# A change to a kernel

A Trainium2 kernel in Tile. Each change is traced through the code before it is run; then its result is given, and at the end why.

## The inputs

From the reference program:

~~~python
D_MODEL = 1024
BATCH = 1
SEQ = 256
DEPTH = 2
N_META = 16
CONV_GROUPS = 8
CONV_GROUP_DIM = 64
D_CONV = CONV_GROUPS * CONV_GROUP_DIM
CONV_WIDTH = 3
MLA_HEADS = 8
QK_NOPE = 64
QK_ROPE = 32
V_HEAD = 64
Q_LORA = 256
KV_LORA = 128
D_MLA = MLA_HEADS * V_HEAD
ROPE_BASE = 10000.0
Q_BLOCK = 128
NEG_INF = -1e30
D_FF = 2816
N_BRANCH = 2
ALPHA = (2 * DEPTH) ** 0.25
BETA = (8 * DEPTH) ** -0.25
LN_EPS = 1e-5
RMS_EPS = 1e-6
IN_SPLITS = (D_CONV, D_CONV, D_CONV, Q_LORA, KV_LORA, QK_ROPE, D_MODEL, D_MODEL)
D_IN = sum(IN_SPLITS)
CHUNK = 64
N_BRANCH_2 = 3
POOL_GROUPS = 4
POOL_GW = 128
POOL_W = POOL_GROUPS * POOL_GW
POOL_WINDOWS = (2, 4, 8, 16)
ML_HEADS = 4
ML_DH = 128
ML_W = ML_HEADS * ML_DH
CONV_W = 4
FOX_HEADS = 8
FOX_DH = 64
FOX_W = FOX_HEADS * FOX_DH
N_EXPERTS = 8
TOP_K = 2
D_FF_EXPERT = 3584
MOE_BLOCK = 128
NORM_EPS = 1e-6
IN_SIZES = (POOL_W, ML_W, ML_W, ML_W, ML_W, ML_HEADS, ML_HEADS, FOX_W, FOX_W, FOX_W, FOX_HEADS, N_BRANCH_2 * D_MODEL)
def setup_inputs(seed=0):
    out = dict(first_inputs(seed))
    for name, value in second_inputs(seed + 1).items():
        if name != "x":
            out[name + "_2"] = value
    return out
def setup_inputs(seed=0):
    import zlib
    import numpy as np
    out = dict(_drawn_inputs(seed))
    spreads = {}
    factors = {'mix_b_gate': 8.0,
     'q_norm_g': 8.0,
     'kv_norm_g': 6.786,
     'ml_b_i_2': 64.0,
     'moe_b_router_2': 3.671}
    for name, (base, spread) in spreads.items():
        noise = np.random.default_rng([zlib.crc32(name.encode()), seed]).standard_normal(out[name].shape)
        drawn = base * np.exp(spread * noise) if base else spread * noise
        out[name] = __import__('jax').numpy.asarray(drawn.astype(out[name].dtype))
    for name, factor in factors.items():
        out[name] = (out[name] * factor).astype(out[name].dtype)
    return out
~~~

## The kernel

This version passes the check below. Parts that the changes do not touch are left out, as marked.

~~~python
from contextlib import ExitStack
import numpy as np
import concourse.bass as bass
import concourse.tile as tile
from concourse import mybir
from concourse._compat import with_exitstack
F32 = mybir.dt.float32
F32R = mybir.dt.float32r
BF16 = mybir.dt.bfloat16
U32 = mybir.dt.uint32
I32 = mybir.dt.int32
AF = mybir.ActivationFunctionType
OP = mybir.AluOpType
AX = mybir.AxisListType
D = 1024
SEQ = 256
META = 16
TF = SEQ + META
TA = TF + 2
L = 2
KD = D // 128
D_FF = 2816
MF = D_FF // 128
ALPHA = (2 * L) ** 0.25
LN_EPS = 1e-5
RMS_EPS = 1e-6
HEADS = 8
MLA_SCALE = 96 ** -0.5
FOX_SCALE = 64 ** -0.5
ML_SCALE = 128 ** -0.5
NEG = -1e30
N_EXP = 8
FIRST = 3
FE = 3584
NFE = FE // 512
MFE = FE // 128
EARLY = (5, 12, 20, 27, 35, 44, 54, 64)
POOL_WINDOWS = (2, 4, 8, 16)
P_LNG, P_LNB, P_BG, P_CW, P_QN, P_KN = 0, 24, 48, 64, 76, 78
P1 = 79
Q_MIX, Q_PS, Q_CW, Q_MN, Q_FFN, Q_B16 = 0, 8, 12, 44, 48, 56
P2 = 72
P2_0 = L * P1
P_FIN = P2_0 + L * P2
P_BR = P_FIN + 8
NPV = P_BR + 8
C_ID, C_TRI, C_STR, C_ROPE, C_RC, C_IOTA, C_I8, C_RK = 0, 128, 256, 384, 656, 720, 976, 984
NCV = 1256
@with_exitstack
def model(ctx, tc, a, out, stop=None):
    nc = tc.nc
    def pool(name, bufs, space=None):
        kw = {} if space is None else {"space": space}
        return ctx.enter_context(tc.tile_pool(name=name, bufs=bufs, **kw))
    cpool = pool("const", 1)
    wpool = pool("wts", 1)
    hpool = pool("hid", 1)
    ps = pool("ps", 4, bass.MemoryType.PSUM)
    cst = cpool.tile([128, NCV], F32, name="cst")
    pv = cpool.tile([128, NPV], F32, name="pv")
    ones = cpool.tile([128, 128], F32, name="ones")
    onesd = cpool.tile([128, 128], F32, name="onesd")
    identb = cpool.tile([128, 128], BF16, name="identb")
    mqkb = cpool.tile([128, 128], BF16, name="mqkb")
    mstb = cpool.tile([128, 128], BF16, name="mstb")
    selb = cpool.tile([96, 8], BF16, name="selb")
# ... lines 67 to 69 left out
    h = hpool.tile([128, KD, TF], F32, tag="h", name="h0")
    cnt = [0]
    def nm(s):
        cnt[0] += 1
        return f"{s}{cnt[0]}"
    def par(c, rows=slice(0, 128)):
        return pv[rows, c:c + 1]
    def psum(tag="mm"):
        return ps.tile([128, 512], F32, tag=tag, name=nm(tag), bufs={"mm": 3, "at": 3, "ov": 2}[tag])
    TMP = {"t": 6, "fx": 4, "cv": 4, "cw": 2, "sg": 2, "d": 2, "pp": 3}
    BASE = ("t", "fx", "sq", "aq", "ax", "r", "mr", "wgb")
    phase = [None]
    def tmp(n=TF, dt=F32, tag="t", bufs=None):
        bufs = TMP[tag] if bufs is None else bufs
        return (tpool if tag in BASE else phase[0]).tile([128, n], dt, tag=tag, name=nm(tag), bufs=bufs)
    def split(dh, dl, src):
        nc.scalar.copy(dh, src)
        nc.vector.tensor_sub(dl, src, dh.bitcast(F32))
    def parts_of(raw):
        w = tuple(wpool.tile([128, 1024], F32R, tag=t, name=nm(t), bufs=5)[:, :raw.shape[1]] for t in ("wh", "wl"))
        with ExitStack() as st:
            if behind and behind[0] > 0:
                behind[0] -= 1
            elif behind:
                for i in behind[1:]:
                    st.enter_context(tc.issue_after(i))
                behind.clear()
            split(w[0], w[1], raw)
        return w
    behind = []
    raws = [wpool] * 3
    def load_parts(src):
        n = 1
        for d in src.shape[1:]:
            n *= d
        raws.append(raws.pop(0))
        raw = raws[-1].tile([128, 2048], F32, tag="raw", name=nm("raw"), bufs=raws.count(raws[-1]))
        dst = raw[:, :n]
        if len(src.shape) == 3:
            dst = dst.rearrange("p (a b) -> p a b", b=src.shape[2])
        nc.sync.dma_start(dst, src)
        return [parts_of(raw[:, c:min(c + 1024, n)]) for c in range(0, n, 1024)]
    class Stream:
        def __init__(self, src, early={}):
            self.src, self.at, self.parts, self.early = src, -1, None, early
        def slot(self, i):
            if i // 2 != self.at:
                self.at = i // 2
                e = self.early.get(self.at)
                self.parts = load_parts(self.src[self.at]) if e is None else [parts_of(t) for t in e]
            return self.parts[i % 2]
        def tile(self, i):
            c = slice(i % 8 * 128, i % 8 * 128 + 128)
            return tuple(w[:, c] for w in self.slot(i // 8))
    def linear(o, ws, i, x, nk):
        for k in range(nk):
            mm3(o, ws.tile(i + k), x(k), k == 0, k == nk - 1)
        return o
    def mm3(o, w, x, start, stop):
        nc.tensor.matmul(o, w[0], x[0], start=start, stop=False)
        nc.tensor.matmul(o, w[0], x[1], start=False, stop=False)
        nc.tensor.matmul(o, w[1], x[0], start=False, stop=stop)
    def mm3r(o, x, w, start, stop):
        nc.tensor.matmul(o, x[0], w[0], start=start, stop=False)
        nc.tensor.matmul(o, x[1], w[0], start=False, stop=False)
        nc.tensor.matmul(o, x[0], w[1], start=False, stop=stop)
    def fmm(o, lhsT, rhs, start=True, stop=True):
        nc.tensor.matmul(o, lhsT, rhs, start=start, stop=stop)
    sctx = ctx.enter_context(ExitStack())
    gpool = pool("parts", 1)
    spool = pool("s4", 12)
    tpool = sctx.enter_context(tc.tile_pool(name="tmp", bufs=1))
    def hl_tiles():
        return tuple(gpool.tile([128, KD, TA], F32R, tag=t, name=nm(t)) for t in ("hh", "hl"))
    class Hidden:
        def __init__(self, norm, c0, g=None, b=None, eps=None, tokens=False):
            self.norm, self.c0, self.g, self.b, self.eps, self.tokens = norm, c0, g, b, eps, tokens
            self.n = TF - c0
            self.i = 0
        def begin(self):
            self.hh, self.hl = hl_tiles()
            if self.norm == "ln":
                for j, c in enumerate((self.g, self.b)):
                    col, dh = pv[:, c:c + KD, None], self.hh[:, :, TF + j:TF + j + 1]
                    nc.vector.tensor_copy(dh, col)
                    nc.vector.tensor_sub(self.hl[:, :, TF + j:TF + j + 1], col, dh.bitcast(F32))
        def x(self, c0=None):
            e = TA if self.norm == "ln" else TF
            c0 = self.c0 if c0 is None else c0
            return lambda k: (self.hh[:, k, c0:e], self.hl[:, k, c0:e])
        def cols(self, c0=None):
            return (TA if self.norm == "ln" else TF) - (self.c0 if c0 is None else c0)
        def add(self, x):
            n, i, c0 = self.n, self.i, self.c0
            if i == 0:
                self.begin()
            dh, dl = self.hh[:, i, c0:TF], self.hl[:, i, c0:TF]
            self.i += 1
            if self.norm is None:
                split(dh, dl, x)
                return
            g = par(self.g + i)
            self.last = nc.scalar.activation(dh, x, AF.Copy, scale=g).ins
            nc.vector.scalar_tensor_tensor(dl, x, g, dh.bitcast(F32), op0=OP.mult, op1=OP.subtract)
            mean = self.norm == "ln"
            q = tmp(tag="sq", bufs=2)[:, :n]
            nc.scalar.activation(q, x, AF.Square)
            if i == 0:
                self.aq, self.ax = q, x
            elif i < KD - 1:
                for a, b in (("aq", q), ("ax", x)):
                    if a == "aq" or mean:
                        o = tmp(tag=a, bufs=1)[:, :n] if i == 1 else getattr(self, a)
                        nc.gpsimd.tensor_add(o, getattr(self, a), b)
                        setattr(self, a, o)
            if i == KD - 1 and self.tokens:
                o = psum("ov")
                for b in range(2):
                    ts = slice(128 * b, 128 * b + 128)
                    fmm(o[:, b:b + 1], self.aq[:, ts], onesd[:, :1], True, False)
                    fmm(o[:, b:b + 1], q[:, ts], onesd[:, :1], False, True)
                self.r = gpool.tile([128, 2], F32, tag="rt", name=nm("rt"), bufs=2)
                inv_sqrt(self.r, o[:, :2], self.eps)
                return
            if self.tokens:
                return
            if i == KD - 2:
                self.s2 = psum("ov")[:, :n]
                fmm(self.s2, onesd, self.aq, True, False)
                if mean:
                    self.s1 = psum("ov")[:, :n]
                    fmm(self.s1, onesd, self.ax, True, False)
            if i == KD - 1:
                if mean:
                    fmm(self.s1, onesd, x, False, True)
                fmm(self.s2, onesd, q, False, True)
                self.scales()
        def scales(self):
# ... lines 208 to 210 left out
            rn = r[:, c0:]
            v = self.s2
            if self.norm == "ln":
                self.mr = tmp(tag="mr", bufs=1)
                mn = self.mr[:, c0:]
                m2 = tmp()[:, :n]
                nc.scalar.activation(m2, self.s1, AF.Square)
                v = tmp()[:, :n]
                nc.vector.tensor_sub(v, self.s2, m2)
            self.done = inv_sqrt(rn, v, self.eps)
            if self.norm == "ln":
                nc.vector.scalar_tensor_tensor(mn, self.s1, -1.0, rn, op0=OP.mult, op1=OP.mult)
        def fix(self, o, c0=None):
            c0 = self.c0 if c0 is None else c0
            n = TF - c0
            if self.norm is None:
                return o[:, :n], None
            t = tmp(tag="fx")[:, :n]
            nc.vector.tensor_mul(t, o[:, :n], self.r[:, c0:])
            if self.norm == "rms":
                return t, None
            w = tpool.tile([128, 2], F32, tag="wgb", name=nm("wgb"), bufs=6)
            nc.vector.tensor_copy(w, o[:, n:n + 2])
            nc.vector.scalar_tensor_tensor(t, self.mr[:, c0:], w[:, 0:1], t, op0=OP.mult, op1=OP.add)
            return t, w[:, 1:2]
        def finish(self, parts=None, nxt=None):
            c0 = self.c0
            for k in range(KD):
                x = h[:, k, c0:]
                nc.vector.tensor_mul(x, x, self.r[:, c0:])
                nc.vector.tensor_add(x, x, self.mr[:, c0:])
                with ExitStack() as st:
                    if nxt is not None and k:
                        st.enter_context(tc.issue_after(nxt.last))
                    nc.scalar.activation(x, x, AF.Identity, scale=par(self.g + k), bias=par(self.b + k))
                if parts is not None:
                    split(parts[0][k // 4][:, k % 4, :self.n], parts[1][k // 4][:, k % 4, :self.n], x)
                if nxt is not None:
                    nxt.add(x)
            if nxt is not None:
                behind[:] = [5] + nxt.done
        def by_token(self):
            o = psum("at")
            for b in range(2):
                nc.tensor.transpose(o[:, b:b + 1], self.r[0:1, META + 128 * b:META + 128 * b + 128], ident[0:1, 0:1])
            t = gpool.tile([128, 2], F32, tag="rt", name=nm("rt"), bufs=2)
            nc.vector.tensor_copy(t, o[:, :2])
            return t
    def inv_sqrt(dst, v, eps, scale=1.0, t=None):
        t = tmp()[:, :dst.shape[1]] if t is None else t
        nc.vector.tensor_scalar(t, v, scale, eps, op0=OP.mult, op1=OP.add)
        nc.scalar.activation(dst, t, AF.Ln)
        e = nc.scalar.activation(dst, dst, AF.Exp, scale=-0.5)
        nc.vector.tensor_mul(t, t, dst)
        nc.vector.scalar_tensor_tensor(t, t, -0.5, dst, op0=OP.mult, op1=OP.mult)
        v = nc.vector.scalar_tensor_tensor(dst, t, 1.5, dst, op0=OP.add, op1=OP.mult)
        return [e.ins, v.ins]
    def log_exp_table():
        tc.keep_in_program_order(nc.scalar.preload_act_table_set("natural_log_exp_and_others"))
    def s4(dt=F32, tag="s4", bufs=None):
        return spool.tile([128, 4, TF], dt, tag=tag, name=nm(tag), bufs=bufs)
    def residual(m, o, nxt, scale):
        hm = h[:, m, nxt.c0:]
        if scale == 1.0:
            nc.vector.tensor_add(hm, o, hm)
        else:
            nc.vector.scalar_tensor_tensor(hm, hm, scale, o, op0=OP.mult, op1=OP.add)
        nxt.add(hm)
    def parts(t, n):
        return lambda k: (t[0][k // 4][:, k % 4, :n], t[1][k // 4][:, k % 4, :n])
    def ffn(hid, up_src, down_src, nxt, scale, early={}, hook=None):
        c0 = hid.c0
        n = TF - c0
        ln = hid.norm == "ln"
        x, w, fix = hid.x(), hid.cols(), hid.fix
        if ln:
            normed = tuple([s4(F32R, tag=t, bufs=2) for _ in range(2)] for t in ("m", "rg"))
            hid.finish(normed)
        ah, al = [], []
        ws = Stream(up_src, early)
        for m in range(MF):
            if m == 3 and hook is not None:
                hook()
            if m == FIRST and ln:
                x, w, fix = parts(normed, n), n, lambda o: (o, None)
            if m % 4 == 0:
                ah.append(s4(F32R))
                al.append(s4(F32R))
            g, u = (linear(psum(t)[:, :w], ws, 16 * m + 8 * j, x, KD) for j, t in enumerate(("mm", "at")))
            g, gb = fix(g)
            s = tmp()[:, :n]
            nc.scalar.activation(s, g, AF.Silu, bias=0.0 if gb is None else gb)
            ub = None
            if hid.norm != "rms":
                u, ub = fix(u)
            act = tmp()[:, :n]
            if ub is None:
                nc.vector.tensor_mul(act, u, s)
            else:
                nc.vector.scalar_tensor_tensor(act, u, ub, s, op0=OP.add, op1=OP.mult)
            split(ah[-1][:, m % 4, :n], al[-1][:, m % 4, :n], act)
        log_exp_table()
        ws = Stream(down_src)
        for m in range(KD):
            o = linear(psum()[:, :n], ws, MF * m, parts((ah, al), n), MF)
            if hid.norm == "rms":
                o, _ = fix(o)
            residual(m, o, nxt, scale)
    def sigmoid(dst, src, nbias=None):
        nc.scalar.activation(dst, src, AF.Exp, scale=-1.0, bias=0.0 if nbias is None else nbias)
        nc.vector.tensor_scalar(dst, dst, 1e18, 1.0, op0=OP.min, op1=OP.add)
        nc.scalar.activation(dst, dst, AF.Ln)
        nc.scalar.activation(dst, dst, AF.Exp, scale=-1.0)
        return dst
# ... lines 325 to 362 left out
        for i, (s, sh) in enumerate(srcs):
# ... lines 364 to 374 left out
    def mixer1(l, hid, nxt):
        c0, cq0 = hid.c0, nxt.c0
        n = TF - cq0
        pb = l * P1
        wi = Stream(a["w_in1"][l])
        at = [0]
        def chunk(cs):
            i = at[0]
            at[0] += KD
            return hid.fix(linear(psum()[:, :hid.cols(cs)], wi, i, hid.x(cs), KD), cs)
# ... lines 385 to 387 left out
        krs, sh = chunk(0)
        krs2 = tmp()
        nc.scalar.activation(krs2, krs, AF.Identity, bias=sh)
# ... lines 391 to 440 left out
        for hd in range(HEADS):
            o = psum()[:, :n]
            for k in range(2):
                mm3(o, wuq.tile(2 * hd + k), (cq[:, k, :n], cq[:, 2 + k, :n]), k == 0, k == 1)
# ... lines 445 to 450 left out
        def scores(s, hd, q0, nk):
            nq = nk - q0
            q, k = qT[hd // 4][:, hd % 4], kT[hd // 4][:, hd % 4]
            fmm(s, q[:, q0:nk], k[:, :nk], True, False)
            fmm(s[:, q0:], identb[:nq, :nq], mqkb[:nq, :nq], False, True)
        attention(qtiles, cq0, scores, lambda b, kn, hd: vt[b][:kn, hd * 64:hd * 64 + 64], ym)
        for j in range(2, 4):
            conv(j)
        hid.finish()
        def gate(dst, i):
            t, sh = chunk(cq0)
            nb = tmp(1, tag="nb", bufs=4)
            nc.vector.scalar_tensor_tensor(nb, sh, -1.0, par(pb + P_BG + i), op0=OP.mult, op1=OP.subtract)
            return sigmoid(dst, t, nb)
        mt = [s4(tag="m", bufs=2) for _ in range(2)]
        rt = [s4(tag="rg", bufs=2) for _ in range(2)]
        wb = Stream(a["w_brc"][l])
        for j in range(KD):
            e = gate(tmp(tag="sg")[:, :n], j)
            o = linear(psum()[:, :n], wb, 4 * j, parts(([yc[0]], [yc[1]]), n), 4)
            nc.vector.tensor_mul(mt[j // 4][:, j % 4, :n], o, e)
        for j in range(KD):
            gate(rt[j // 4][:, j % 4, :n], 8 + j)
        mh = [s4(F32R), s4(F32R)]
        ml = [s4(F32R), s4(F32R)]
        wb = Stream(a["w_brm"][l])
        for j in range(KD):
            r = rt[j // 4][:, j % 4, :n]
            o = linear(psum()[:, :n], wb, 4 * j, parts(([ym[0]], [ym[1]]), n), 4)
            nc.vector.tensor_mul(r, o, r)
            nc.vector.tensor_add(r, r, mt[j // 4][:, j % 4, :n])
            split(mh[j // 4][:, j % 4, :n], ml[j // 4][:, j % 4, :n], r)
        wo = Stream(a["w_o"][l])
        for j in range(KD):
            residual(j, linear(psum()[:, :n], wo, KD * j, parts((mh, ml), n), KD), nxt, ALPHA)
    def mixer2(l, hid, nxt, ahead=None):
        n, c0 = SEQ, META
        pb = P2_0 + l * P2
        wi = Stream(a["w_in2"][l])
        at = [0]
        hh, hl = hid.hh, hid.hl
        rt_ = hid.by_token()
        def chunk():
            i = at[0]
            at[0] += KD
            return linear(psum()[:, :n], wi, i, hid.x(), KD)
        def tokens(o, b, x, w, start, stop):
            tk = slice(c0 + 128 * b, c0 + 128 * b + 128)
            mm3r(o, (hh[:, x, tk], hl[:, x, tk]), w, start, stop)
        def values(src):
            ws = Stream(src)
            o = [psum(), psum()]
            for k in range(KD):
                s = ws.slot(k // 2)
                cs = slice(k % 2 * 512, k % 2 * 512 + 512)
                for b in range(2):
                    tokens(o[b], b, k, (s[0][:, cs], s[1][:, cs]), k == 0, k == KD - 1)
            v = s4().rearrange("p a b -> p (a b)")[:, :1024].rearrange("p (a b) -> p a b", a=2)
            for b in range(2):
                nc.scalar.activation(v[:, b], o[b], AF.Copy, scale=rt_[:, b:b + 1])
            return v
        wg = load_parts(a["w_gt2"][l])[0]
        o = psum("at")
        for k in range(KD):
            ks = slice(k * 16, k * 16 + 16)
            mm3(o[:16, :n], (wg[0][:, ks], wg[1][:, ks]), hid.x()(k), k == 0, k == KD - 1)
        t = tmp()
        nc.scalar.copy(t[:16, :n], o[:16, :n])
        o = psum("at")
        for b in range(2):
            nc.tensor.transpose(o[:, b * 16:b * 16 + 16], t[:16, b * 128:b * 128 + 128], ident[:16, :16])
        gt = tmp(32, tag="gt", bufs=1).rearrange("p (b j) -> p b j", b=2)
        for b in range(2):
            nc.vector.scalar_tensor_tensor(gt[:, b], o[:, b * 16:b * 16 + 16], rt_[:, b:b + 1],
                                           pv[:, pb + Q_B16:pb + Q_B16 + 16], op0=OP.mult, op1=OP.add)
        f = gt[:, :, 4:16]
        lf = tmp(24, tag="lf", bufs=1).rearrange("p (b j) -> p b j", b=2)
        t = tmp(24, tag="lg", bufs=1).rearrange("p (b j) -> p b j", b=2)
        nc.vector.scalar_tensor_tensor(t, f, -1.0, f, op0=OP.mult, op1=OP.max)
        nc.scalar.activation(t, t, AF.Exp, scale=-1.0)
        nc.scalar.activation(t, t, AF.Ln, bias=1.0)
        nc.vector.scalar_tensor_tensor(lf, f, 0.0, t, op0=OP.min, op1=OP.subtract)
        o = psum("at")
        fmm(o[:, :12], tri, lf[:, 0])
        fmm(o[:, 12:24], ones, lf[:, 0], True, False)
        fmm(o[:, 12:24], tri, lf[:, 1], False, True)
        ai = tmp(8, tag="ai", bufs=1).rearrange("p (b j) -> p b j", b=2)
        nc.vector.tensor_sub(ai, gt[:, :, :4], o[:, :24].rearrange("p (b j) -> p b j", b=2)[:, :, :4])
        def thrice(x):
            m = x.shape[2]
            t = tmp(192).rearrange("p (b i j) -> p b i j", b=2, i=3)
            nc.gpsimd.memset(t, 0.0)
            nc.vector.tensor_copy(t[:, :, :, :m], x[:, :, None].to_broadcast([128, 2, 3, m]))
            return t.rearrange("p b i j -> p b (i j)")
        def rows(x):
            m = x.shape[2]
            o = psum("at")
            fmm(o[:m, :128], x[:, 0], tri)
            fmm(o[:m, 128:256], x[:, 0], ones, True, False)
            fmm(o[:m, 128:256], x[:, 1], tri, False, True)
            return o[:m, :256]
        def pieces(tag, src):
            t = phase[0].tile([96, n], BF16, tag=tag, name=nm(tag), bufs=1)
            nc.scalar.copy(t, src)
            nc.gpsimd.tensor_sub(src, src, t)
            nc.scalar.copy(t[32:64], src[32:64])
            nc.scalar.copy(t[64:], src[64:])
            nc.gpsimd.tensor_sub(src[64:], src[64:], t[64:])
            nc.scalar.copy(t[64:], src[64:])
            return t
        fr = tmp(tag="fr", bufs=1)[:96, :n]
        nc.scalar.activation(fr, rows(thrice(lf[:, :, 4:])), AF.Copy, scale=-1.0)
        fr = pieces("frb", fr)
        br = tmp(tag="br", bufs=1)[:4, :n]
        nc.scalar.copy(br, rows(lf[:, :, :4]))
        o = psum("at")
        ai3 = thrice(ai)
# ... lines 568 to 570 left out
        for t in cm:
            nc.gpsimd.memset(t[:96, :128], 0.0)
        nc.vector.tensor_scalar_max(cm[0][:96, 128:], o[:96, :n], 0.0)
        for i in range(8):
            s, d = cm[i % 2], cm[1 - i % 2]
            nc.vector.tensor_max(d[:96, 128:], s[:96, 128:], s[:96, 128 - (1 << i):128 + SEQ - (1 << i)])
        mr = cm[0][:96, 128:]
        nm_ = tmp(tag="fr", bufs=1)[:96, :n]
        nmt = tmp(tag="nm", bufs=1)[:4, :n]
        nc.vector.tensor_scalar_mul(nm_, mr, -1.0)
        nc.vector.scalar_tensor_tensor(nmt, mr[:4], -1.0, br, op0=OP.mult, op1=OP.subtract)
        o = psum("at")
        for b in range(2):
            nc.tensor.transpose(o[:, 4 * b:4 * b + 4], nmt[:, b * 128:b * 128 + 128], ident[:4, :4])
        em = tmp(8, tag="em", bufs=1)
        nc.scalar.activation(em, o[:, :8], AF.Exp)
        nm_ = pieces("nmb", nm_)
        def pick(r):
            return selb[:, r:r + 1].to_broadcast([96, 128])
        up, wa, wc = s4(), s4(), s4()
        for t in (up, wa, wc):
            nc.gpsimd.memset(t[:, :, :16], 0.0)
        for j in range(4):
            nc.vector.tensor_mul(up[:, j, 16:], chunk(), hid.r[:, c0:])
        src = up
        for i, dst in enumerate((wa, wc, wa, wc)):
            nc.gpsimd.tensor_add(dst[:, i:, 16:], src[:, i:, 16:], src[:, i:, 16 - (1 << i):TF - (1 << i)])
            src = dst
        fq, fk = s4(), s4()
        for t, sc in ((fq, FOX_SCALE), (fk, 1.0)):
            for j in range(4):
                nc.vector.scalar_tensor_tensor(t[:, j, :n], chunk(), sc, hid.r[:, c0:], op0=OP.mult, op1=OP.mult)
        fv = values(a["w_fv2"][l])
        dp = s4(F32R), s4(F32R)
        for g, w in enumerate(POOL_WINDOWS):
            sm, x = (wa, wc)[g % 2][:, g, 16:], up[:, g, 16:]
            t = tmp(16, tag="pw", bufs=2)
            nc.vector.tensor_mul(t, sm[:, :16], cst[:, C_RC + 16 * g:C_RC + 16 * g + 16])
            nc.vector.tensor_sub(t, t, x[:, :16])
            nc.vector.scalar_tensor_tensor(sm, sm, 1.0 / w, x, op0=OP.mult, op1=OP.subtract)
            nc.vector.tensor_copy(sm[:, :16], t)
            split(dp[0][:, g, :n], dp[1][:, g, :n], sm)
        wg = load_parts(a["w_pg"][l])[0]
        yp = s4(F32R), s4(F32R)
        for g in range(4):
            o = psum()[:, :n]
            gs = slice(g * 128, g * 128 + 128)
            mm3(o, (wg[0][:, gs], wg[1][:, gs]), (dp[0][:, g, :n], dp[1][:, g, :n]), True, True)
            t = tmp()[:, :n]
            nc.vector.tensor_scalar_mul(t, o, par(pb + Q_PS + g))
            split(yp[0][:, g, :n], yp[1][:, g, :n], t)
        qk = s4(), s4()
        for i, t in enumerate(qk):
            for j in range(4):
                u, _ = hid.fix(chunk())
                w = pb + Q_CW + 4 * i + j
                y = tmp(tag="cw")[:, :n]
                nc.vector.tensor_scalar_mul(y, u, par(w + 24))
# ... lines 629 to 637 left out
        def scores(s, hd, q0, nk):
            r0 = 64 * (hd % 2)
            fmm(s, fq[r0:r0 + 64, hd // 2, q0:nk], fk[r0:r0 + 64, hd // 2, :nk], True, False)
            fmm(s, pick(hd), fr[:, :nk], False, False)
            fmm(s[:, q0:], identb, mqkb, False, True)
# ... lines 643 to 645 left out
        for hd in range(4):
            hs = slice(hd * 128, hd * 128 + 128)
            pp = []
            for b in range(2):
# ... lines 650 to 657 left out
                p = tmp(tag="pp")[:, :m]
                nc.vector.scalar_tensor_tensor(p, o[:, :m], ML_SCALE, d, op0=OP.mult, op1=OP.mult)
                pp.append(p)
            num = psum("ov")
            for b in range(2):
                fmm(num[:, 128 * b:n], mv[:, b, hs], pp[b], b == 0, b == 1)
                for s in range(b + 1):
                    fmm(dn[:, 4 * b + hd:4 * b + hd + 1], pp[s][:, 128 * (b - s):128 * (b - s) + 128], ones[:, :1],
                        s == 0, s == b)
            nc.scalar.copy(hm[:, hd, :n], num[:, :n])
            q = tmp(tag="d")[:, :n]
            nc.scalar.activation(q, num[:, :n], AF.Square)
            for b in range(2):
                fmm(dn[:, 8 + 4 * b + hd:9 + 4 * b + hd], q[:, 128 * b:128 * b + 128], ones[:, :1])
        fc = tmp(32, tag="fc", bufs=1)
        nc.vector.scalar_tensor_tensor(fc[:, :8], dn[:, :8], -1.0, em, op0=OP.mult, op1=OP.max)
        nc.vector.tensor_max(fc[:, :8], dn[:, :8], fc[:, :8])
        nc.vector.reciprocal(fc[:, :8], fc[:, :8])
        nc.vector.tensor_mul(fc[:, 8:16], fc[:, :8], fc[:, :8])
        nc.vector.tensor_mul(fc[:, 16:24], dn[:, 8:16], fc[:, 8:16])
        inv_sqrt(fc[:, 24:32], fc[:, 16:24], RMS_EPS, 1.0 / 128)
        nc.vector.tensor_mul(fc[:, :8], fc[:, :8], fc[:, 24:32])
        ym = s4(F32R), s4(F32R)
        for hd in range(4):
            o = psum("at")
            for b in range(2):
                fmm(o[:, b * 128:b * 128 + 128], fc[:, 4 * b + hd:4 * b + hd + 1].to_broadcast([128, 128]), ident)
            x = hm[:, hd, :n]
            nc.vector.tensor_mul(x, x, so[:, hd, :n])
            nc.vector.scalar_tensor_tensor(x, x, par(pb + Q_MN + hd), o[:, :n], op0=OP.mult, op1=OP.mult)
            split(ym[0][:, hd, :n], ym[1][:, hd, :n], x)
        mt = [s4(tag="m", bufs=2) for _ in range(2)]
        rt = [s4(tag="rg", bufs=2) for _ in range(2)]
        for j in range(KD):
            sigmoid(rt[j // 4][:, j % 4, :n], hid.fix(chunk())[0])
        wb = Stream(a["w_brp"][l])
        for j in range(KD):
            e = sigmoid(tmp(tag="sg")[:, :n], hid.fix(chunk())[0])
            o = linear(psum()[:, :n], wb, 4 * j, parts(([yp[0]], [yp[1]]), n), 4)
            nc.vector.tensor_mul(mt[j // 4][:, j % 4, :n], o, e)
        wb = Stream(a["w_brf"][l])
        for j in range(KD):
            r, m = rt[j // 4][:, j % 4, :n], mt[j // 4][:, j % 4, :n]
            o = linear(psum()[:, :n], wb, 4 * j, parts(([yf[0]], [yf[1]]), n), 4)
            nc.vector.tensor_mul(r, o, r)
            nc.gpsimd.tensor_add(m, m, r)
        mh = [s4(F32R), s4(F32R)]
        ml = [s4(F32R), s4(F32R)]
        wb = Stream(a["w_brl"][l])
        for j in range(KD):
            e = sigmoid(tmp(tag="sg")[:, :n], hid.fix(chunk())[0])
            o = linear(psum()[:, :n], wb, 4 * j, parts(([ym[0]], [ym[1]]), n), 4)
            nc.vector.tensor_mul(e, o, e)
            nc.vector.tensor_add(e, e, mt[j // 4][:, j % 4, :n])
            split(mh[j // 4][:, j % 4, :n], ml[j // 4][:, j % 4, :n], e)
        wo = Stream(a["w_o2"][l])
        for j in range(KD):
            if j == 1 and ahead is not None:
                ahead()
            residual(j, linear(psum()[:, :n], wo, KD * j, parts((mh, ml), n), KD), nxt, 1.0)
    wr = gpool.tile([128, 2, 64], F32R, tag="wr", name="wr")
    def first_slots():
        def load():
            t = tmp(64)
            nc.sync.dma_start(t, a["w_rt"])
            split(wr[:, 0], wr[:, 1], t)
            for i in (0, 1, 2, 3, 6, 7, 4, 5):
                e, b = divmod(EARLY[i], 6 * NFE)
                early[e][b] = []
                for j in range(2):
                    tag = ("s4", "m", "rg")[max(0, i - 5)]
                    t = s4(tag=tag, bufs=None if tag == "s4" else 2).rearrange("p a b -> p (a b)")[:, :1024]
                    nc.sync.dma_start(t, a["moe"][e, b][:, j * 1024:j * 1024 + 1024])
                    early[e][b].append(t)
        early = [{}, {}]
        return early, load
    def experts(hid, early):
        nonlocal tpool
        base = META
        hh, hl = hid.hh, hid.hl
# ... lines 738 to 740 left out
        rpool = mctx.enter_context(tc.tile_pool(name="route", bufs=1))
        def keep(n, dt=F32):
            return rpool.tile([128, n], dt, tag=nm("k"), name=nm("keep"))
# ... lines 744 to 803 left out
        epool = mctx.enter_context(tc.tile_pool(name="exp", bufs=1))
        raws.append(epool)
        def et(n, tag, dt=F32, bufs=2):
            return epool.tile([128, n], dt, tag=tag, name=nm(tag), bufs=bufs)
        todo, now = [], [0]
        def later(n, f):
            todo.append((now[0] + n, f))
        def tick(n=1):
            now[0] += n
            while True:
                due = [x for x in todo if x[0] <= now[0]]
                if not due:
                    break
                x = min(due, key=lambda x: x[0])
                todo.remove(x)
                x[1]()
        def onehot(cols, r):
            m = len(cols)
            d = et(512, "oh", F32R)[:, :256 * m].rearrange("p (b s) -> p b s", b=2)
            for i, (pcol, scol) in enumerate(cols):
                for b in range(2):
                    nc.vector.tensor_scalar(d[:, b, i * 128:i * 128 + 128], cst[:, C_IOTA + r:C_IOTA + r + 128],
                                            pcol(b), scol(b), op0=OP.is_equal, op1=OP.mult)
            return d
# ... lines 828 to 834 left out
            def step(k):
                o = psum()
                for i in range(2):
                    for b in range(2):
                        nc.tensor.matmul(o[:, i * 256:i * 256 + w], ht[i][:, b, k * 128:k * 128 + 128], d[:, b],
                                         start=b == 0, stop=b == 1)
                nc.scalar.copy(xg[0][k // 4][:, k % 4, :w], o[:, :w])
                nc.vector.tensor_copy(xg[1][k // 4][:, k % 4, :w], o[:, 256:256 + w])
            return xg, [lambda k=k: step(k) for k in range(KD)]
        def back(d, gcol):
            o = psum("at")
            for b in range(2):
                nc.tensor.transpose(o[:, b * 128:b * 128 + 128], d[:, b].bitcast(F32), ident)
            for b in range(2):
                fmm(o[:, 256:258], d[:, b].bitcast(F32), gcol(b), b == 0, b == 1)
            dt = et(256, "dt", F32R)
            nc.scalar.copy(dt, o[:, :256])
            gs = et(2, "gs")
            nc.vector.tensor_copy(gs, o[:, 256:258])
            return dt, gs
        def expert(w, xg, c, dt, gs, down=(), last=False):
            ah, al = zip(*((s4(F32R), s4(F32R)) for _ in range(4)))
            def silu(f, t, g):
                nc.scalar.activation(t, g, AF.Silu, scale=gs[:, 0:1])
                if last and f == NFE - 1:
                    log_exp_table()
            def mlp(f, g, u):
                t, act = et(512, "sg"), et(512, "act")
                later(2, lambda: silu(f, t, g))
                later(3, lambda: nc.vector.tensor_mul(act, u, t))
                def flip():
                    o = psum("at")
                    for j in range(4):
                        nc.tensor.transpose(o[:, j * 128:j * 128 + 128], act[:, j * 128:j * 128 + 128], ident)
                    fs = slice(f % 2 * 512, f % 2 * 512 + 512)
                    split(flat(ah[f // 2])[:, fs], flat(al[f // 2])[:, fs], o)
                later(5, flip)
# ... lines 872 to 896 left out
            yh, yl = flat(s4(F32R)), flat(s4(F32R))
            def scale(j):
                js = slice(j * 512, j * 512 + 512)
                nc.scalar.activation(yh[:, js], y[j], AF.Copy, scale=gs[:, 1:2])
                nc.vector.scalar_tensor_tensor(yl[:, js], y[j], gs[:, 1:2], yh[:, js].bitcast(F32),
                                               op0=OP.mult, op1=OP.subtract)
            def scatter(k):
                o = psum()
                for j in range(2):
                    for i, x in enumerate((yh, yl)):
                        nc.tensor.matmul(o[:, j * 256:j * 256 + 256], x[:, (k + j) * 128:(k + j) * 128 + 128], dt,
                                         start=i == 0, stop=i == 1)
                hk = h[:, k:k + 2, META:]
                nc.vector.tensor_add(hk, o.rearrange("p (j t) -> p j t", j=2), hk)
# ... lines 911 to 933 left out
        def flat(t):
            return t.rearrange("p a b -> p (a b)")
        def col(t, e):
            return lambda b: t[:, 8 * b + e:8 * b + e + 1]
        def half(d, i):
            return d[:, :, i * 128:i * 128 + 128]
# ... lines 940 to 943 left out
        def way(e, d):
            ways[e] = back(half(d, e % 2), lambda b: gr[:, b, e])
# ... lines 946 to 948 left out
        for e in range(N_EXP):
# ... lines 950 to 956 left out
            expert(Stream(a["moe"][e], early[e] if e < 2 else {}), xg, e % 2 * 128, *ways[e], down, e == N_EXP - 1)
            xg = nxt or xg
        tick(100)
        final()
        n = nc.values_load(mosti[0:1, 0:1], min_val=0, max_val=SEQ)
        with tc.If(n > 128):
            with tc.For_i(0, N_EXP, 1) as e:
                cols = et(8, "cols", bufs=1)
                for i, t in enumerate((pos, sel)):
                    nc.vector.tensor_copy(cols[:, 2 * i:2 * i + 2].rearrange("p (b e) -> p b e", e=1),
                                          t.rearrange("p (b e) -> p b e", b=2)[:, :, bass.ds(e, 1)])
                nc.vector.tensor_copy(cols[:, 4:8].rearrange("p (b e j) -> p b e j", b=2, e=1), gr[:, :, bass.ds(e, 1)])
                d = onehot([(lambda b: cols[:, b:b + 1], lambda b: cols[:, 2 + b:3 + b])], 128)
                xg, steps = gather(d, False)
                for fn in steps:
                    fn()
                w = a["moe"][bass.ds(e, 1)].rearrange("e n p f -> (e n) p f")
                expert(Stream(w), xg, 0, *back(d, lambda b: cols[:, 4 + 2 * b:6 + 2 * b]))
                tick(100)
            log_exp_table()
            final()
    def dump(t):
        nc.sync.dma_start(out, t[:, :, META:])
        sctx.close()
    first = wpool.tile([128, 2048], F32, tag="raw", name="first", bufs=3)
    hid = Hidden(None, 0)
    for i in range(2):
        nc.sync.dma_start(h[:, 4 * i:4 * i + 4], a["hT"][:, 4 * i:4 * i + 4])
        nc.sync.dma_start(first[:, i * 1024:i * 1024 + 1024], a["f1u"][0, 0][:, i * 1024:i * 1024 + 1024])
        for k in range(4 * i, 4 * i + 4):
            hid.add(h[:, k])
    def tables():
        nc.sync.dma_start(pv, a["pv"])
        nc.sync.dma_start(cst, a["cst"])
        t = tmp(264)
        nc.sync.dma_start(t, a["msk"])
        nc.vector.memset(ones, 1.0)
        nc.vector.memset(onesd, 1.0 / D)
        nc.vector.tensor_copy(identb, ident)
        nc.vector.tensor_copy(mqkb, t[:, :128])
        nc.vector.tensor_copy(mstb, t[:, 128:256])
        nc.vector.tensor_copy(selb, t[:96, 256:])
    for l in range(L):
        pb = l * P1
        nxt = Hidden("ln", 0, pb + P_LNG, pb + P_LNB, 4 * LN_EPS)
        if l == 0:
            early = {0: [first[:, :1024], first[:, 1024:]]}
            ffn(hid, a["f1u"][l], a["f1d"][l], nxt, 2 * ALPHA, early, tables)
        else:
            ffn(hid, a["f1u"][l], a["f1d"][l], nxt, 2 * ALPHA)
        hid = nxt
        if stop == (l, 0):
            hid.finish()
            dump(h)
            return
        c0 = META if l == L - 1 else 0
        nxt = Hidden("ln", c0, pb + P_LNG + 8, pb + P_LNB + 8, LN_EPS)
        with tc.tile_pool(name=nm("phase"), bufs=1) as phase[0]:
            mixer1(l, hid, nxt)
        hid = nxt
        if stop == (l, 1):
            hid.finish()
            dump(h)
            return
        nxt = Hidden("ln", c0, pb + P_LNG + 16, pb + P_LNB + 16, 4 * LN_EPS)
        ffn(hid, a["f2u"][l], a["f2d"][l], nxt, 2 * ALPHA)
        hid = nxt
        if stop == (l, 2):
            hid.finish()
            dump(h)
            return
    nxt = Hidden("rms", META, P2_0 + Q_MIX, eps=RMS_EPS)
    hid.finish(nxt=nxt)
    hid = nxt
    for l in range(L):
        pb = P2_0 + l * P2
        nxt = Hidden("rms", META, pb + Q_FFN, eps=RMS_EPS, tokens=l == L - 1)
        with tc.tile_pool(name=nm("phase"), bufs=1) as phase[0]:
            early, load = first_slots()
            mixer2(l, hid, nxt, load if l == L - 1 else None)
        hid = nxt
        if stop == (2 + l, 0):
            dump(h)
            return
        if l == 0:
            nxt = Hidden("rms", META, pb + P2 + Q_MIX, eps=RMS_EPS)
            ffn(hid, a["fu2"], a["fd2"], nxt, 1.0)
            hid = nxt
        else:
            experts(hid, early)
        if stop == (2 + l, 1):
            dump(h)
            return
def _cols(w):
    k, n = w.shape
    return w.reshape(k // 128, 128, n // 128, 128).transpose(2, 1, 0, 3)
def _flat(c):
    m, _, k, _ = c.shape
    return c.transpose(0, 2, 1, 3).reshape(m * k // 16, 16, 128, 128).transpose(0, 2, 1, 3).reshape(-1, 128, 2048)
def _vec(v):
    return v.reshape(-1, 128).T
def _constants():
# ... lines 1059 to 1063 left out
    f = np.float32(1.0) / np.float32(10000.0) ** (np.arange(0, 32, 2, dtype=np.float32) / np.float32(32))
    ang = np.arange(TF, dtype=np.float32)[:, None] * f[None]
    co, si = np.cos(ang).T, np.sin(ang).T
    co, si = np.concatenate([co, co]), np.concatenate([-si, si])
    c[64:, C_ROPE:C_ROPE + TF] = np.concatenate([co, si]) * np.float32(MLA_SCALE)
    c[:, C_RK:C_RK + TF] = np.concatenate([co, co, si, si])
    t = np.arange(SEQ)
# ... lines 1071 to 1075 left out
def _masks():
    i = np.arange(128)
    m = np.where(i[None] <= i[:, None], 0.0, NEG)
    return np.concatenate([m, m.T, i[:, None] % 32 == np.arange(8)], 1).astype(np.float32)
# ... lines 1080 to 1101 left out
def pack(v):
# ... lines 1103 to 1109 left out
    def each(f, *ws):
        return np.stack([f(*(w[l] for w in ws)) for l in range(ws[0].shape[0])])
    def up(g, u):
        return np.stack([_cols(g), _cols(u)], 2).reshape(MF, 128, 2048)
    def linear(w):
        return _flat(_cols(w))
    def win1(w):
        kr, sw = w[:, 1920:1952], np.concatenate([w[:, 1936:1952], w[:, 1920:1936]], 1)
        cs = [w[:, 1792:1920], kr, kr, sw, sw, w[:, 1536:1792]]
        for j in range(4):
            cs += [w[:, o + 128 * j:o + 128 * j + 128] for o in (1024, 512, 0)]
        return linear(np.concatenate(cs + [w[:, 1952:]], 1))
    def uq(w):
        w = w.reshape(256, HEADS, 96)
        return linear(np.concatenate([w, w[:, :, 80:], w[:, :, 64:80]], 2).reshape(256, 1024))[0]
    def ukv(w):
        w = w.reshape(128, HEADS, 128)
        return np.concatenate([w[:, :, :64].reshape(128, 512), w[:, :, 64:].reshape(128, 512)], 1)
# ... lines 1128 to 1137 left out
    def win2(w):
        cs = [w[:, o:o + 512] for o in (0, 2568, 3080, 512, 1024, 2048)]
        return linear(np.concatenate(cs + [w[:, 6160:], w[:, 4112:6160]], 1))
    def rows(w):
        return w.reshape(KD, 128, -1).transpose(1, 0, 2).reshape(128, -1)
    def vals(w):
        return rows(w).reshape(128, 2, 2048).transpose(1, 0, 2)
# ... lines 1145 to 1161 left out
def kernel(**inputs):
    import concourse.bacc as bacc
    from concourse.bass_utils import run_bass_kernel_spmd
    nc = bacc.Bacc("TRN2", target_bir_lowering=False, num_devices=1)
    arrays = {f"in_{k}": x for k, x in pack(inputs).items()}
    args = {k[3:]: nc.dram_tensor(k, x.shape, mybir.dt.from_np(x.dtype), kind="ExternalInput").ap()
            for k, x in arrays.items()}
    out = nc.dram_tensor("out", (128, KD, SEQ), F32, kind="ExternalOutput").ap()
    with tile.TileContext(nc) as tc:
        model(tc, args, out)
    got = run_bass_kernel_spmd(nc, [arrays], core_ids=[0]).results[0]["out"]
    return got.transpose(2, 1, 0).reshape(1, SEQ, D)
~~~

## The check

Each version is built for the chip and then run in the instruction-level simulator with its race detector on. The run must end, and the outputs must be finite and agree with the reference within bounds. A version can fail by a data race, a semaphore race, a deadlock, NaN or inf, wrong values, a read of memory that it has not written, or a refusal by the build. The simulator fills memory that was never written with NaN and refuses most reads of bytes that still belong to an earlier tile. Tile gives a tile its slot at its first write; tiles of one tag take their slots in the order in which the code first writes them, while other ready work may be reordered; a deadlock over slots is found when the kernel is built. The race detector takes semaphore waits and drains, with what follows from them, as order. Queue order serves between TensorE's matmuls and transposes, except in the row-tile case below; on another engine it does not order a compute instruction's write after an earlier compute instruction's read, whatever the distance. It also counts as data races, when nothing orders them, two engines on one PSUM bank and 32-partition quadrant, reads included; two matmuls from different row tiles of one tiling mode into one bank and quadrant; and two Pool instructions in which different Q7 cores both read or both write the same 16 partitions, the cores being counted from each operand's start partition. A wait on an engine's compute instruction covers its earlier compute instructions. Most reads of SBUF or PSUM bytes last written under another tensor's name are refused, padding included.

## Change 1, to the kernel above

~~~diff
--- before.py
+++ after.py
@@ -43,7 +43,9 @@
 P2_0 = L * P1
 P_FIN = P2_0 + L * P2
 P_BR = P_FIN + 8
-NPV = P_BR + 8
+P_CG = P_BR + 8
+P_CB = P_CG + 8
+NPV = P_CB + 8
 C_ID, C_TRI, C_STR, C_ROPE, C_RC, C_IOTA, C_I8, C_RK = 0, 128, 256, 384, 656, 720, 976, 984
 NCV = 1256
 @with_exitstack
@@ -139,15 +141,18 @@
     gpool = pool("parts", 1)
     spool = pool("s4", 12)
     tpool = sctx.enter_context(tc.tile_pool(name="tmp", bufs=1))
-    def hl_tiles():
-        return tuple(gpool.tile([128, KD, TA], F32R, tag=t, name=nm(t)) for t in ("hh", "hl"))
+    def hl_tiles(dt=F32R):
+        return tuple(gpool.tile([128, KD, TA], dt, tag=t, name=nm(t)) for t in ("hh", "hl"))
     class Hidden:
-        def __init__(self, norm, c0, g=None, b=None, eps=None, tokens=False):
+        def __init__(self, norm, c0, g=None, b=None, eps=None, tokens=False, aside=False):
             self.norm, self.c0, self.g, self.b, self.eps, self.tokens = norm, c0, g, b, eps, tokens
-            self.n = TF - c0
-            self.i = 0
+            self.n, self.i, self.aside = TF - c0, 0, aside
         def begin(self):
+            if self.aside:
+                self.q = tuple([s4(F32R, tag=t, bufs=2) for _ in range(2)] for t in ("m", "rg"))
+                return
             self.hh, self.hl = hl_tiles()
+            self.q = tuple([t[:, :4], t[:, 4:]] for t in (self.hh, self.hl))
             if self.norm == "ln":
                 for j, c in enumerate((self.g, self.b)):
                     col, dh = pv[:, c:c + KD, None], self.hh[:, :, TF + j:TF + j + 1]
@@ -156,14 +161,16 @@
         def x(self, c0=None):
             e = TA if self.norm == "ln" else TF
             c0 = self.c0 if c0 is None else c0
-            return lambda k: (self.hh[:, k, c0:e], self.hl[:, k, c0:e])
+            return lambda k: self.part(k, slice(c0, e))
+        def part(self, k, cols):
+            return tuple(t[k // 4][:, k % 4, cols] for t in self.q)
         def cols(self, c0=None):
             return (TA if self.norm == "ln" else TF) - (self.c0 if c0 is None else c0)
         def add(self, x):
             n, i, c0 = self.n, self.i, self.c0
             if i == 0:
                 self.begin()
-            dh, dl = self.hh[:, i, c0:TF], self.hl[:, i, c0:TF]
+            dh, dl = self.part(i, slice(c0, TF))
             self.i += 1
             if self.norm is None:
                 split(dh, dl, x)
@@ -220,21 +227,22 @@
             self.done = inv_sqrt(rn, v, self.eps)
             if self.norm == "ln":
                 nc.vector.scalar_tensor_tensor(mn, self.s1, -1.0, rn, op0=OP.mult, op1=OP.mult)
-        def fix(self, o, c0=None):
+        def fix(self, o, c0=None, rows=128):
             c0 = self.c0 if c0 is None else c0
             n = TF - c0
             if self.norm is None:
                 return o[:, :n], None
-            t = tmp(tag="fx")[:, :n]
-            nc.vector.tensor_mul(t, o[:, :n], self.r[:, c0:])
+            t = tmp(tag="fx")[:rows, :n]
+            nc.vector.tensor_mul(t, o[:rows, :n], self.r[:rows, c0:])
             if self.norm == "rms":
                 return t, None
-            w = tpool.tile([128, 2], F32, tag="wgb", name=nm("wgb"), bufs=6)
-            nc.vector.tensor_copy(w, o[:, n:n + 2])
-            nc.vector.scalar_tensor_tensor(t, self.mr[:, c0:], w[:, 0:1], t, op0=OP.mult, op1=OP.add)
+            w = tpool.tile([128, 2], F32, tag="wgb", name=nm("wgb"), bufs=6)[:rows]
+            nc.vector.tensor_copy(w, o[:rows, n:n + 2])
+            nc.vector.scalar_tensor_tensor(t, self.mr[:rows, c0:], w[:, 0:1], t, op0=OP.mult, op1=OP.add)
             return t, w[:, 1:2]
-        def finish(self, parts=None, nxt=None):
+        def finish(self, parts=None, nxt=None, gb=None):
             c0 = self.c0
+            g, b = gb or (self.g, self.b)
             for k in range(KD):
                 x = h[:, k, c0:]
                 nc.vector.tensor_mul(x, x, self.r[:, c0:])
@@ -242,7 +250,7 @@
                 with ExitStack() as st:
                     if nxt is not None and k:
                         st.enter_context(tc.issue_after(nxt.last))
-                    nc.scalar.activation(x, x, AF.Identity, scale=par(self.g + k), bias=par(self.b + k))
+                    nc.scalar.activation(x, x, AF.Identity, scale=par(g + k), bias=par(b + k))
                 if parts is not None:
                     split(parts[0][k // 4][:, k % 4, :self.n], parts[1][k // 4][:, k % 4, :self.n], x)
                 if nxt is not None:
@@ -483,20 +491,19 @@
         wo = Stream(a["w_o"][l])
         for j in range(KD):
             residual(j, linear(psum()[:, :n], wo, KD * j, parts((mh, ml), n), KD), nxt, ALPHA)
-    def mixer2(l, hid, nxt, ahead=None):
+    def mixer2(l, hid, nxt, ahead=None, raw=None):
         n, c0 = SEQ, META
         pb = P2_0 + l * P2
         wi = Stream(a["w_in2"][l])
         at = [0]
-        hh, hl = hid.hh, hid.hl
-        rt_ = hid.by_token()
-        def chunk():
+        early = raw or hid
+        def chunk(x=hid):
             i = at[0]
             at[0] += KD
-            return linear(psum()[:, :n], wi, i, hid.x(), KD)
+            return linear(psum()[:, :x.cols()], wi, i, x.x(), KD)
         def tokens(o, b, x, w, start, stop):
             tk = slice(c0 + 128 * b, c0 + 128 * b + 128)
-            mm3r(o, (hh[:, x, tk], hl[:, x, tk]), w, start, stop)
+            mm3r(o, hid.part(x, tk), w, start, stop)
         def values(src):
             ws = Stream(src)
             o = [psum(), psum()]
@@ -513,9 +520,28 @@
         o = psum("at")
         for k in range(KD):
             ks = slice(k * 16, k * 16 + 16)
-            mm3(o[:16, :n], (wg[0][:, ks], wg[1][:, ks]), hid.x()(k), k == 0, k == KD - 1)
+            mm3(o[:16, :early.cols()], (wg[0][:, ks], wg[1][:, ks]), early.x()(k), k == 0, k == KD - 1)
         t = tmp()
-        nc.scalar.copy(t[:16, :n], o[:16, :n])
+        if raw is None:
+            nc.scalar.copy(t[:16, :n], o[:16, :n])
+        else:
+            u, sh = raw.fix(o, rows=16)
+            nc.scalar.activation(t[:16, :n], u, AF.Identity, bias=sh)
+        up, wa, wc = s4(), s4(), s4()
+        for x in (up, wa, wc):
+            nc.gpsimd.memset(x[:, :, :16], 0.0)
+        us = []
+        for j in range(4):
+            u = chunk(early)
+            if raw is None:
+                nc.vector.tensor_mul(up[:, j, 16:], u, hid.r[:, c0:])
+            else:
+                us.append(raw.fix(u))
+        if raw is not None:
+            raw.finish(nxt=hid, gb=raw.post)
+        for j, (u, sh) in enumerate(us):
+            nc.vector.scalar_tensor_tensor(up[:, j, 16:], u, sh, hid.r[:, c0:], op0=OP.add, op1=OP.mult)
+        rt_ = hid.by_token()
         o = psum("at")
         for b in range(2):
             nc.tensor.transpose(o[:, b * 16:b * 16 + 16], t[:16, b * 128:b * 128 + 128], ident[:16, :16])
@@ -587,11 +613,6 @@
         nm_ = pieces("nmb", nm_)
         def pick(r):
             return selb[:, r:r + 1].to_broadcast([96, 128])
-        up, wa, wc = s4(), s4(), s4()
-        for t in (up, wa, wc):
-            nc.gpsimd.memset(t[:, :, :16], 0.0)
-        for j in range(4):
-            nc.vector.tensor_mul(up[:, j, 16:], chunk(), hid.r[:, c0:])
         src = up
         for i, dst in enumerate((wa, wc, wa, wc)):
             nc.gpsimd.tensor_add(dst[:, i:, 16:], src[:, i:, 16:], src[:, i:, 16 - (1 << i):TF - (1 << i)])
@@ -686,8 +707,10 @@
             nc.vector.tensor_mul(x, x, so[:, hd, :n])
             nc.vector.scalar_tensor_tensor(x, x, par(pb + Q_MN + hd), o[:, :n], op0=OP.mult, op1=OP.mult)
             split(ym[0][:, hd, :n], ym[1][:, hd, :n], x)
-        mt = [s4(tag="m", bufs=2) for _ in range(2)]
-        rt = [s4(tag="rg", bufs=2) for _ in range(2)]
+        if raw is None:
+            mt, rt = ([s4(tag=t, bufs=2) for _ in range(2)] for t in ("m", "rg"))
+        else:
+            mt, rt = ([t[:, :4], t[:, 4:]] for t in hl_tiles(F32))
         for j in range(KD):
             sigmoid(rt[j // 4][:, j % 4, :n], hid.fix(chunk())[0])
         wb = Stream(a["w_brp"][l])
@@ -988,6 +1011,9 @@
     def tables():
         nc.sync.dma_start(pv, a["pv"])
         nc.sync.dma_start(cst, a["cst"])
+        for dst, c in ((P_CG, P_LNG), (P_CB, P_LNB)):
+            c += (L - 1) * P1 + 16
+            nc.vector.tensor_mul(pv[:, dst:dst + 8], pv[:, c:c + 8], pv[:, P2_0 + Q_MIX:P2_0 + Q_MIX + 8])
         t = tmp(264)
         nc.sync.dma_start(t, a["msk"])
         nc.vector.memset(ones, 1.0)
@@ -1018,22 +1044,24 @@
             hid.finish()
             dump(h)
             return
-        nxt = Hidden("ln", c0, pb + P_LNG + 16, pb + P_LNB + 16, 4 * LN_EPS)
+        if l == L - 1:
+            nxt = Hidden("ln", c0, P_CG, P_CB, 4 * LN_EPS)
+            nxt.post = pb + P_LNG + 16, pb + P_LNB + 16
+        else:
+            nxt = Hidden("ln", c0, pb + P_LNG + 16, pb + P_LNB + 16, 4 * LN_EPS)
         ffn(hid, a["f2u"][l], a["f2d"][l], nxt, 2 * ALPHA)
         hid = nxt
         if stop == (l, 2):
-            hid.finish()
+            hid.finish(gb=hid.post if l == L - 1 else None)
             dump(h)
             return
-    nxt = Hidden("rms", META, P2_0 + Q_MIX, eps=RMS_EPS)
-    hid.finish(nxt=nxt)
-    hid = nxt
+    raw, hid = hid, Hidden("rms", META, P2_0 + Q_MIX, eps=RMS_EPS, aside=True)
     for l in range(L):
         pb = P2_0 + l * P2
         nxt = Hidden("rms", META, pb + Q_FFN, eps=RMS_EPS, tokens=l == L - 1)
         with tc.tile_pool(name=nm("phase"), bufs=1) as phase[0]:
             early, load = first_slots()
-            mixer2(l, hid, nxt, load if l == L - 1 else None)
+            mixer2(l, hid, nxt, load if l == L - 1 else None, raw if l == 0 else None)
         hid = nxt
         if stop == (2 + l, 0):
             dump(h)
~~~

### Trace

1. The diff, hunk by hunk.
- Constants: `P_CG`, `P_CB` are added; `NPV` and `pv` grow by 16 columns.
- `hl_tiles(dt)` takes a dtype; tags `hh`, `hl` of `gpool` (1 slot each). `Hidden` gains `aside` (parts in tags `m`, `rg`, 2 slots each) and `q`.
- `x`, `part`, `add` index through `q`.
- `fix` gains `rows`; tags `fx` (4 slots), `wgb` (6 slots).
- `finish` gains `gb`.
- `mixer2` gains `raw`; `chunk(x)` writes `x.cols()` PSUM columns; `rt_` moves down.
- The gate matmul and the four `up` chunks read `early`; `raw.finish` moves in; `up, wa, wc` (tag `s4`, 12 slots) are allocated earlier.
- The old `up` block is removed.
- With `raw`, `mt`, `rt` come from `hl_tiles(F32)`.
- `tables` writes the two products into `pv`.
- Main loop: the last `ln` uses `P_CG`, `P_CB`, `post`; `raw` goes to layer 0.

2. Constants. `P2_0` = 158, `P_FIN` = 302, `P_BR` = 310; `NPV` goes from 318 to 334. `P_CG` = 318, `P_CB` = 326. The DMA `nc.sync.dma_start(pv, a["pv"])` targets the whole tile. The lines of `_params` that shape `a["pv"]` are left out, so the width match is not decided here; the diff has no hunk there. `tables` reads c = 0+79+16 = 95 and 24+79+16 = 119, the same columns as `post`. It writes 318:334 before the last ffn reads them, and Tile tracks the write after the DMA.

3. Algebra. `add` stores x·g·g2, and `begin` appends columns g·g2 and b·g2. `fix` returns r·W(x·g·g2) + mr·W(g·g2), with shift W(b·g2). The sum is W(g2·LN(x)). The rms factor comes later: `rt_` for the gates, and `(u + sh) * hid.r` for `up`. `finish` applies the plain g, b from `post`, and `hid.add` scales by `Q_MIX`. The values agree with the old path.

4. Shapes. `raw.c0` = 16 and `cols()` = 274−16 = 258 ≤ 512 columns; `fix` reads 0:256 and 256:258. The gate output is `o[:16, :258]`, with all `fix` operands on partitions 0–15; `o` is the only PSUM input. With `raw` None, `cols()` = 256 = n. Aside parts are `[128,4,272]` F32R and are read at 16:272. `part(k)` of `hh` gives `t[:, 4:][:, k%4]`, for k = 7 plane 7. All legal.

5. Tag `fx`, 4 slots. Does the gate `fix` plus four `us` entries (five tiles) fit? fx1 is the gate tile; fx2–fx5 are held until after `raw.finish`. fx5 needs fx1's slot. fx1's last reader is `nc.scalar.activation(t[:16, :n], u, AF.Identity, bias=sh)`, which depends only on that `fix`. It is released. `finish` and `add` take no `fx` tile. `wgb` holds five of six. This closes.

6. Tag `t`, 6 slots. The gate tile `t` now lives until the transposes after `by_token`. `hid.scales` for rms takes one `t` tile in `inv_sqrt`, so two are live. Closed by count.

7. Tags `r`, `mr`. `hid.r` is written while `raw.r` may be live. The allocation in `scales` (lines 208–210) is left out. All reads of `raw.r` (five `fix` calls, eight `finish` trips) come before `hid.scales` in the code, and none needs `hid.r`. Even one slot forms no cycle. `mr` is not allocated for rms.

8. Tags `m`, `rg` for the aside parts. The earlier holders are `normed` of the last ffn, last read by its up matmuls, which finish before `raw` exists. The aside tiles take both slots of each tag and are read up to the last `chunk()` in the `w_brl` loop. With `raw`, `mt`/`rt` no longer use these tags. For l = 0 `load` is not called. The next users are layer 1's `mt`/`rt`, since `ffn` with rms allocates no `normed`. No conflict.

9. Tags `hh`, `hl`, 1 slot each. Order of first writes: `raw` parts, then `rt` (`hl`), `mt` (`hh`), then `nxt.begin`. `raw` parts are last read by the fourth `chunk(early)`, long before the `sigmoid` into `rt`. `mt` is last read in the `w_brl` loop, `rt` in the `w_brf` loop. `nxt.add` follows the `w_o2` linear, which needs all of `mh`/`ml`, so both are released. Reads: `rt[j//4][:, j%4, :n]` is written by `sigmoid`, and `mt` by `tensor_mul` over the same `:n` columns, before any read. Same byte size as F32R.

10. Tag `s4`, 12 slots. On entry the last ffn's `ah`/`al` hold 6+6 = 12 slots, released by its down matmuls. The memsets of `up, wa, wc` wait for three of them. Do those releases wait on GpSimd work behind the memsets? The `add` sums of `raw` on GpSimd depend on down matmuls, while the down matmuls depend on no GpSimd work behind the memsets; they come earlier in the code too. No cycle. Between the new and the old position of `up` no printed line allocates `s4` (`thrice` uses `tmp`; lines 568–570 are left out). The peak count is unchanged.

11. Weight stream. `wi` tiles 0–31 are still the pool chunks in order j = 0..3, and `fq` starts at 32. `wg` takes one `wh`/`wl` slot of five; four chunks take four more, each released by its matmuls. `behind[:] = [5] + nxt.done` is now set after those loads. The next five `parts_of` calls pass, and the sixth split is queued behind `inv_sqrt` of `hid`. That `inv_sqrt` depends on `h`, `s2` and a `t` slot, not on any weight split, so the edge closes no cycle.

12. `issue_after(nxt.last)` in `finish`: each Identity activation follows the previous `add` Copy. That Copy needs an `m` slot, free by step 8.

13. PSUM. `mm` tiles of the four chunks are released by `raw.fix` at once, as `t` and `w` are SBUF copies. `raw.s1`, `raw.s2` hold both `ov` slots until `raw.scales`; `hid.s2` comes at i = 6 of `finish`, which already needs `raw.r` and `raw.mr`. The gate `at` tile is now read by VectorE alone; `by_token` and the transposes take the other slots. The matmuls of `chunk(early)` read `raw` parts, while `finish` rewrites `h`, a different tile.

14. Remaining uses of the removed names `hh`, `hl`, and `rt_`. In printed `mixer2` lines `tokens` was the only user; `values` reads `rt_` at call time, after its assignment. Lines 629–657 are partly left out. `nxt` of each layer is not aside, so `ffn` and `experts` still see `hh`/`hl`.

15. Weighing. No fault certain or possible follows from the printed lines. The riskiest new accesses are the fifth `fx` tile, closed by the gate activation's early read, and `mt`/`rt` in the single `hh`/`hl` slots, closed by `raw` parts being last read in `chunk(early)`. The open points are the width of `a["pv"]` and the 64 extra bytes per partition in `pv`, where the total cannot be formed. The version is expected to pass.

Verdict before the run: it passes the check (chance of passing: 77 in 100).

### Result

The version passed the check.

## Why change 1 passed

A near version deadlocked:

~~~text
DeadlockException: Deadlock detected!
Tile rg2453_15645 (needed by I-15684, InstActivation from kernel.py::328) is waiting for a slot of tag 'rg' of pool 's4' (bufs=2); all of that tag's slots are held by rg2142_14126, rg2143_14127.
Tile fx2479_15826 (needed by I-15827, InstTensorTensor from kernel.py::236) is waiting for a slot of tag 'fx' of pool 'tmp' (bufs=4); all of that tag's slots are held by fx2461_15682, fx2463_15713, fx2470_15754, fx2472_15785.
Tile mm2489_15904 (needed by I-15905, InstMatmult from kernel.py::131) is waiting for a slot of tag 'mm' of pool 'ps' (bufs=3); all of that tag's slots are held by mm2473_15791, mm2480_15832, mm2482_15863.
[cut]
~~~

From that version to this one (the hunks that bear on the fault; 2 others are left out):

~~~diff
--- before.py
+++ after.py
@@ -142,6 +142,6 @@
     spool = pool("s4", 12)
     tpool = sctx.enter_context(tc.tile_pool(name="tmp", bufs=1))
-    def hl_tiles():
-        return tuple(gpool.tile([128, KD, TA], F32R, tag=t, name=nm(t)) for t in ("hh", "hl"))
+    def hl_tiles(dt=F32R):
+        return tuple(gpool.tile([128, KD, TA], dt, tag=t, name=nm(t)) for t in ("hh", "hl"))
     class Hidden:
         def __init__(self, norm, c0, g=None, b=None, eps=None, tokens=False, aside=False):
@@ -708,6 +708,8 @@
             nc.vector.scalar_tensor_tensor(x, x, par(pb + Q_MN + hd), o[:, :n], op0=OP.mult, op1=OP.mult)
             split(ym[0][:, hd, :n], ym[1][:, hd, :n], x)
-        mt = [s4(tag="m", bufs=2) for _ in range(2)]
-        rt = [s4(tag="rg", bufs=2) for _ in range(2)]
+        if raw is None:
+            mt, rt = ([s4(tag=t, bufs=2) for _ in range(2)] for t in ("m", "rg"))
+        else:
+            mt, rt = ([t[:, :4], t[:, 4:]] for t in hl_tiles(F32))
         for j in range(KD):
             sigmoid(rt[j // 4][:, j % 4, :n], hid.fix(chunk())[0])
~~~

The tightest place is tags `m` and `rg`, two slots each. With `aside=True`, `begin` puts the layer 0 parts of `hid` into all four slots. Every `chunk()` reads them, up to the last one in the `w_brl` loop. The line that keeps this right is `mt, rt = ([t[:, :4], t[:, 4:]] for t in hl_tiles(F32))`. It uses the single `hh`/`hl` slots, whose `raw` parts are last read by the fourth `chunk(early)`.

The near version kept `rt = [s4(tag="rg", bufs=2) ...]` for layer 0. In its message `rg2453` waits while `rg2142` and `rg2143` hold both slots; these are the aside parts, the only `rg` tiles with reads still to come at that point. The waiting activation, at line 328, is the first one of `sigmoid` into `rt`. It would release an `fx` tile, so four `fix` results fill `fx` and `fx2479` waits. Three unread chunks fill `mm`, and `mm2489` waits. That matmul reads the aside parts, so they are never released.

The rule comes from the code's `bufs` counts and the message: a tile needs a free slot of its tag at its first write, and a slot frees only after its holder's last access, here a read. Before the change these `s4` lines were safe because `hid` lived in `hh`/`hl` and `normed` was already dead. The pass is a simulator result; the chip was not run.

The trace in hindsight. Steps 8 and 9 decided it: the aside parts hold both slots of `m` and `rg` through the `w_brl` loop, and `mt`/`rt` move to `hh`/`hl` after the last read of the `raw` parts. The near deadlock lies exactly there. Step 15 named the fifth `fx` tile first; the near message's `fx` shortage belongs to the `sigmoid` loop instead, as its `fx` tiles are numbered after `rg2453`. Steps 2, 6, 7, 10 and 14 rested on left-out lines. The pass settles those doubts for the build and simulator: the width of `a["pv"]`, the 64 extra bytes per partition, and the slots of `r`.

To carry over. When a change parks a long-lived tile in a tag that other tiles also use, list every later allocation of that tag up to the parked tile's last read and count them against `bufs`. A new tile whose first write comes before that last read in the dependency chain needs a spare slot or another tag with a dead holder.
